# A change to a kernel

A Trainium2 kernel in raw Bass. Each change is traced through the code before it is run; then its result is given, and at the end why.

## The inputs

From the reference program:

~~~python
D_MODEL = 1024
BATCH = 1
SEQ = 2048
DEPTH = 1
MEM_LEN = 256
GLA_HEADS = 4
GLA_DK = D_MODEL // 16
GLA_DV = D_MODEL // 8
GLA_KW = GLA_HEADS * GLA_DK
GLA_WIDTH = GLA_HEADS * GLA_DV
GLA_GATE_RANK = 16
GLA_TAU = 16.0
GLA_CHUNK = 64
CONV_CH = D_MODEL // 4
CONV_WIDTH = 3
XA_HEADS = 4
XA_DH = D_MODEL // 16
XA_WIDTH = XA_HEADS * XA_DH
MIX_WIDTH = GLA_WIDTH + CONV_CH + XA_WIDTH
IN_SIZES = (GLA_KW, GLA_KW, GLA_WIDTH, GLA_WIDTH, GLA_GATE_RANK,
            CONV_CH, CONV_CH, CONV_CH, XA_WIDTH)
IN_COLS = sum(IN_SIZES)
D_FF = 4 * D_MODEL
LN_EPS = 1e-5
RMS_EPS = 1e-6
kernel_name = "hybrid_gla_shortconv_memxattn_deepnorm"
_drawn_inputs = setup_inputs
def setup_inputs(seed: int = 0) -> dict:
    key = jax.random.key(seed)
    ks = jax.random.split(key, 20)
    f32 = jnp.float32
    beta = (8.0 * DEPTH) ** -0.25
    def nrm(k, shape, scale):
        return jax.random.normal(k, shape, f32) * scale
    L = DEPTH
    return {
        "x": jax.random.normal(ks[0], (BATCH, SEQ, D_MODEL), f32),
        "mem": jax.random.normal(ks[1], (BATCH, MEM_LEN, D_MODEL), f32),
        "w_in": nrm(ks[2], (L, D_MODEL, IN_COLS), D_MODEL ** -0.5),
        "w_gate_up": nrm(ks[3], (L, GLA_GATE_RANK, GLA_KW), GLA_GATE_RANK ** -0.5),
        "b_gate": nrm(ks[4], (L, GLA_KW), 0.1),
        "conv_w": nrm(ks[5], (L, CONV_WIDTH, CONV_CH), CONV_WIDTH ** -0.5),
        "gla_norm_g": 1.0 + nrm(ks[6], (L, GLA_DV), 0.02),
        "w_mem_kv": nrm(ks[7], (L, D_MODEL, 2 * XA_WIDTH), D_MODEL ** -0.5),
        "w_out": nrm(ks[8], (L, MIX_WIDTH, D_MODEL), beta * MIX_WIDTH ** -0.5),
        "ln1_g": 1.0 + nrm(ks[9], (L, D_MODEL), 0.02),
        "ln1_b": nrm(ks[10], (L, D_MODEL), 0.02),
        "w_ff1": nrm(ks[11], (L, D_MODEL, D_FF), D_MODEL ** -0.5),
        "w_ff2": nrm(ks[12], (L, D_FF, D_MODEL), beta * D_FF ** -0.5),
        "ln2_g": 1.0 + nrm(ks[13], (L, D_MODEL), 0.02),
        "ln2_b": nrm(ks[14], (L, D_MODEL), 0.02),
    }
def setup_inputs(seed=0):
    import zlib
    import numpy as np
    out = dict(_drawn_inputs(seed))
    spreads = {}
    factors = {'b_gate': 6.1,
     'gla_norm_g': 22.899,
     'ln1_g': 2.734,
     'ln1_b': 2.766,
     'ln2_g': 7.522,
     'ln2_b': 7.883,
     'mem': 3.957,
     'w_mem_kv': 3.886}
    for name, (base, spread) in spreads.items():
        noise = np.random.default_rng([zlib.crc32(name.encode()), seed]).standard_normal(out[name].shape)
        drawn = base * np.exp(spread * noise) if base else spread * noise
        out[name] = __import__('jax').numpy.asarray(drawn.astype(out[name].dtype))
    for name, factor in factors.items():
        out[name] = (out[name] * factor).astype(out[name].dtype)
    return out
~~~

## The kernel

This version passes the check below. Parts that the changes do not touch are left out, as marked.

~~~python
from contextlib import ExitStack
import concourse.bass as bass
from concourse import mybir
F32 = mybir.dt.float32
F32R = mybir.dt.float32r
U8 = mybir.dt.uint8
ALU = mybir.AluOpType
ACT = mybir.ActivationFunctionType
AX_X = mybir.AxisListType.X
P = 128
BLK = 512
CH = 128
# ... lines 13 to 20 left out
RING = 4
# ... lines 22 to 35 left out
def three_products(pe):
    def three(dst, a_hi, a_lo, b_hi, b_lo, first, last, onto=False):
        pe.matmul(dst, a_hi, b_lo, start=first, stop=False, skip_group_check=onto)
        pe.matmul(dst, a_lo, b_hi, start=False, stop=False, skip_group_check=onto)
        return pe.matmul(dst, a_hi, b_hi, start=False, stop=last, skip_group_check=onto)
    return three
def hybrid_layer(nc, x, mem, w_in, w_gate_up, b_gate, conv_w, gla_norm_g, w_mem_kv, w_out,
                 ln1_g, ln1_b, w_ff1, w_ff2, ln2_g, ln2_b, normed, out):
    S, D = x.shape[1], x.shape[2]
    KT = D // P
# ... lines 46 to 48 left out
    HALF = S // 2
    NT = HALF // P
    assert (KT, NBLK, M, DFF) == (8, 4, 256, 4096)
    x_rows = x[0]
    out_rows = out[0]
# ... lines 54 to 72 left out
    with ExitStack() as ctx:
        def sb(name, shape, dt=F32):
            return ctx.enter_context(nc.sbuf_tensor(name, shape, dt))
        def sem(name):
            return ctx.enter_context(nc.semaphore(name))
        raw = sb("raw", [P, RAW, 1024])
        w_hi = sb("w_hi", [P, RING, 1024], F32R)
        w_lo = sb("w_lo", [P, RING, 1024], F32R)
        ident = sb("ident", [P, P])
        eps_ln = sb("eps_ln", [P, 1])
        stats = sb("stats", [P, 4, 2, 6])
        mvar = sb("mvar", [P, 4, 2])
        rstd = sb("rstd", [P, 4])
        nmean = sb("nmean", [P, 4])
        ff = Shared()
        ff.g1_col = sb("g1_col", [P, KT])
        ff.b1_col = sb("b1_col", [P, KT])
        ff.stats = sb("f_stats", [P, NT, 2, 6])
        ff.mvar = sb("f_mvar", [P, NT, 2])
        ff.rstd = sb("f_rstd", [P, NT])
        ff.nmean = sb("f_nmean", [P, NT])
# ... lines 94 to 96 left out
        with ExitStack() as expand:
            def expand_sb(name, shape, dt=F32):
                return expand.enter_context(nc.sbuf_tensor(name, shape, dt))
# ... lines 100 to 109 left out
            with ExitStack() as late:
                ff.x_hi = late.enter_context(nc.sbuf_tensor("x_hi", [P, 4, 7, 512], F32R))
                ff.x_lo = late.enter_context(nc.sbuf_tensor("x_lo", [P, 4, 7, 512], F32R))
            with ExitStack() as early:
                early.enter_context(nc.sbuf_tensor("x_hi_first", [P, 3, 7, 512], F32R))
                x_ops2 = early.enter_context(nc.sbuf_tensor("x_ops2", [P, 1792], F32))
                early.enter_context(nc.sbuf_tensor("x_hi_rest", [P, 1792], F32))
                early.enter_context(nc.sbuf_tensor("x_lo_first", [P, 3, 7, 512], F32R))
                early.enter_context(nc.sbuf_tensor("x_lo_part", [P, 1560], F32))
                x_piece2 = early.enter_context(nc.sbuf_tensor("x_piece2", [P, 1024], F32))
            ff.w_raw = [raw[:, 0, :], raw[:, 1, :], w_b12[:, :], w_b22[:, :]]
            ff.x_piece_of = [x_piece, x_piece2]
            ff.x_ops_of = [ff.x_ops, x_ops2]
        with ExitStack() as contract:
# ... lines 124 to 129 stand in the diff
            ff.g2_row = contract_sb("g2_row", [P, D])
            ff.b2_row = contract_sb("b2_row", [P, D])
        rows = sb("rows", [P, 4, D])
        y_hi = sb("y_hi", [P, KT, BLK], F32R)
        y_lo = sb("y_lo", [P, KT, BLK], F32R)
# ... lines 135 to 172 left out
        main_banks = ctx.enter_context(nc.psum_tensor("main", [P, RING, 512], F32))
        main = [main_banks[:, i, :] for i in range(RING)]
        sc_banks = ctx.enter_context(nc.psum_tensor("sc", [P, 2, 512], F32))
        sc = [sc_banks[:, i, :] for i in range(2)]
        ob = ctx.enter_context(nc.psum_tensor("ob", [P, 512], F32))
        aux = ctx.enter_context(nc.psum_tensor("aux", [P, 512], F32))
        raw_landed = [sem(f"raw_landed{i}") for i in range(RAW)]
        hi_done, lo_done, row_used = sem("hi_done"), sem("lo_done"), sem("row_used")
        main_done = sem("main_done")
        main_free = [sem(f"main_free{i}") for i in range(RING)]
# ... lines 183 to 193 left out
        ln_stats, ln_rstd, ln_out = sem("ln_stats"), sem("ln_rstd"), sem("ln_out")
# ... lines 195 to 200 left out
        ff.banks, ff.main_banks, ff.sc_banks = [sc[0], sc[1], ob, aux], main_banks, sc_banks
        ff.main, ff.xg_banks = main, [[sc[0], sc[1]], [ob, aux]]
        ff.col_landed = sem("col_landed")
        ff.x_piece_landed = [sem(f"x_piece_landed{i}") for i in range(2)]
        ff.xg_done, ff.x_evac, ff.x_sum = sem("xg_done"), sem("x_evac"), sem("x_sum")
        ff.x_hi_done, ff.x_lo_done = sem("x_hi_done"), sem("x_lo_done")
        ff.w1_landed = [sem(f"w1_landed{i}") for i in range(4)]
        ff.w_sum, ff.slot_used = sem("w_sum"), sem("slot_used")
        ff.sem, ff.raw, ff.w_hi, ff.w_lo, ff.ident, ff.eps_ln = sem, raw, w_hi, w_lo, ident, eps_ln
        ff.hi_done, ff.lo_done, ff.row_used = hi_done, lo_done, row_used
        ff.main_free, ff.main_done, ff.stored = main_free, main_done, stored
        ff.first_slot = 28 * NBLK + 4
        ff.h_dram = nc.dram_tensor("h_dram", (2, 7, 16, P, 512), F32, kind="Internal").ap()
        ff.t_dram = nc.dram_tensor("t_dram", (4, 16, P, 512), F32, kind="Internal").ap()
        ff.xop_dram = nc.dram_tensor("xop_dram", (P, 4, 7, 512), F32, kind="Internal").ap()
        block = ctx.enter_context(nc.Block())
        def mixer_blocks_over(eng):
            eng.wait_ge(lo_done, 28 * NBLK)
# ... lines 219 to 249 left out
        def _(sp):
            def load(t, j, source):
                if not (isinstance(t, int) and slot_n(t, j) < RAW):
                    sp.wait_ge(lo_done, slot_n(t, j) - RAW + 1)
                shape = source.shape
                dst = raw[:, j % RAW, :].rearrange("p (k n) -> p k n", k=shape[1])
                sp.dma_start(dst, source).then_inc(raw_landed[j % RAW], 16)
# ... lines 257 to 269 left out
            sp.wait_ge(lo_done, ff.first_slot - 1)
            sp.dma_start(w1_block(ff.w_raw[0]), w1_source(w1_v, 0, 0)).then_inc(ff.w1_landed[0], 16)
            sp.wait_ge(lo_done, ff.first_slot)
            sp.dma_start(w1_block(ff.w_raw[1]), w1_source(w1_v, 0, 1)).then_inc(ff.w1_landed[1], 16)
            sp.wait_ge(row_used, ROWS_USED_B)
            sp.dma_start(w1_block(ff.w_raw[3]), w1_source(w1_v, 0, 3)).then_inc(ff.w1_landed[3], 16)
            sp.wait_ge(row_used, ROWS_USED_B + 1)
            sp.dma_start(w1_block(ff.w_raw[2]), w1_source(w1_v, 0, 2)).then_inc(ff.w1_landed[2], 16)
        @block.gpsimd
        def _(pool):
# ... lines 280 to 289 left out
            pool.memset(eps_ln[:, :], LN_EPS).then_inc(const_done, 1)
# ... lines 291 to 310 left out
            for l, s in enumerate(LEVELS[:6]):
# ... lines 312 to 315 left out
            for l, s in enumerate(LEVELS[:6]):
# ... lines 317 to 328 left out
            def store_normed(t, j):
                pool.wait_ge(ln_out, 4 * (t - 1) + j + 1)
                pool.nop(nofuse=True)
                pool.dma_start(normed[bass.ds(BLK * (t - 1) + P * j, P), :], rows[:, j, :]).then_inc(stored[j], 16)
            def y_low(t, i):
# ... lines 334 to 336 left out
                pool.tensor_tensor(y_lo[:, Y_TILE[i], :], src, y_hi[:, Y_TILE[i], :].bitcast(F32), ALU.subtract
# ... lines 338 to 376 left out
        def _(pe):
            three = three_products(pe)
# ... lines 379 to 385 left out
            def column_quarter(t, j, q):
                if q == 0:
                    pe.wait_ge(lo_done, slot_n(t, j) + 1)
                    pe.wait_ge(main_free[j % 4], turn(t, j))
                hi = w_hi[:, j % RING, :].rearrange("p (k n) -> p k n", k=KT)
                lo = w_lo[:, j % RING, :].rearrange("p (k n) -> p k n", k=KT)
                for k in (2 * q, 2 * q + 1):
                    ins = three(main[j % 4][:, :], hi[:, k, :], lo[:, k, :], xT_hi[:, k, :], xT_lo[:, k, :],
# ... lines 394 to 399 left out
            def row_piece(t, j0, i, c, a_hi, a_lo, kt0):
                j = j0 + i
                if c == 0:
                    pe.wait_ge(lo_done, slot_n(t, j) + 1)
                if i == 0:
                    pe.wait_ge(main_free[c], turn(t, j0))
                hi = w_hi[:, j % RING, :].rearrange("p (k n) -> p k n", k=2)
                lo = w_lo[:, j % RING, :].rearrange("p (k n) -> p k n", k=2)
                tok = slice(P * c, P * c + P)
# ... lines 409 to 427 left out
            def score(t, hp, c):
                tok = slice(CH * c, CH * c + CH)
# ... lines 430 to 454 left out
            def attend(t, hp, c):
                tok = slice(CH * c, CH * c + CH)
# ... lines 457 to 589 left out
            for i in range(2):
                pe.wait_ge(lo_done, i + 1)
                for k in range(KT):
                    hi = w_hi[:, i, P * k:P * k + P]
                    lo = w_lo[:, i, P * k:P * k + P]
                    ins = three(main[i][:, 0:M], hi, lo, xT_hi[:, k, 0:M], xT_lo[:, k, 0:M], k == 0, k == KT - 1)
                ins.then_inc(main_done, 1)
            for i in range(2):
                pe.wait_ge(lo_done, 3 + i)
                for m in range(2):
                    for k in range(4):
                        tok = slice(P * m, P * m + P)
# ... lines 602 to 638 left out
        def _(act):
            def split(t, j):
                act.wait_ge(raw_landed[j % RAW], 16 * (raw_turn(t, j) + 1))
                reuse(act, t, j)
                act.activation(w_hi[:, j % RING, :], raw[:, j % RAW, :], ACT.Copy).then_inc(hi_done, 1)
# ... lines 644 to 647 left out
            def xT_part(n, uses, b, j):
                act.wait_ge(sc_done[b], uses + 1)
                act.activation(xT_hi[:, 4 * b:4 * b + 4, P * j:P * j + P],
                               sc[b][:, :].rearrange("p (k n) -> p k n", k=4), ACT.Copy).then_inc(xt_hi_done, 1)
# ... lines 652 to 660 left out
            def y_part(t, i):
# ... lines 662 to 669 left out
                act.activation(y_hi[:, Y_TILE[i], :], src, ACT.Copy).then_inc(yhi_ready, 1)
            def gate_copy(t, h, steps):
# ... lines 672 to 680 left out
                act.activation(rr[:, h, :], rr[:, h, :], ACT.Ln, bias=ones[:, 0:1]).then_inc(soft_ready, 1)
            def exponentials_q(t, hp):
                act.wait_ge(expo_ready, 4 * t + 2 * hp + 1)
                act.activation(q_lev[:, :, :], q_lev[:, :, :], ACT.Exp, scale=1.0 / TAU).then_inc(exp_ready, 1)
            def exponentials_k(t, hp):
# ... lines 686 to 694 left out
                act.activation(decay_last[:, hp, :], b_last[:, hp, :], ACT.Exp, scale=1.0 / TAU).then_inc(exp_ready, 1)
# ... lines 696 to 699 left out
            def copy_o(t, hp, c):
# ... lines 701 to 703 left out
                act.activation(oT[:, :, CH * c:CH * c + CH], ob[:, 0:2 * CH].rearrange("p (e n) -> p e n", e=2),
                               ACT.Copy).then_inc(ob_free, 1)
# ... lines 706 to 710 left out
            def inverse_rms(t, hp, e):
                use = AUX_USES * t + AUX_GLA + AUX_PAIR * hp + 5 + e
                act.wait_ge(aux_done, use + 1)
                act.activation(rr[:, e, :], aux[:, :], ACT.Ln, scale=1.0 / DV, bias=eps_rms[:, :]).then_inc(aux_free, 1)
                act.wait_ge(aux_free, use + 1)
                act.activation(rr[:, e, :], rr[:, e, :], ACT.Exp, scale=-0.5).then_inc(rms_ready, 1)
            def sigmoid(t, g, steps):
# ... lines 718 to 725 left out
                act.activation(buf, buf, ACT.Exp, scale=-1.0).then_inc(gin_ready, 1)
            def conv_c(t, ch):
# ... lines 728 to 730 left out
                act.activation(gin[:, ch, :], main[j % 4][:, :], ACT.Copy).then_inc(main_free[j % 4], 1)
            def copy_tile(t, j, dst, scale=1.0):
                tile_done(t, j)
                act.activation(dst, main[j % 4][:, :], ACT.Copy, scale=scale).then_inc(main_free[j % 4], 1)
            def normalise(t, c, steps):
                act.wait_ge(ln_stats, 4 * (t - 1) + c + 1)
                steps.mark(act.activation(rstd[:, c:c + 1], mvar[:, c, 1:2], ACT.Ln, bias=eps_ln[:, :]))
                steps.settle()
                steps.mark(act.activation(rstd[:, c:c + 1], rstd[:, c:c + 1], ACT.Exp, scale=-0.5))
                steps.settle()
                steps.mark(act.activation(nmean[:, c:c + 1], nmean[:, c:c + 1], ACT.Copy, scale=rstd[:, c:c + 1]))
                steps.settle()
                act.activation(rows[:, c, :], rows[:, c, :], ACT.Identity, scale=rstd[:, c:c + 1],
                               bias=nmean[:, c:c + 1]).then_inc(ln_out, 1)
            def mixer_block(t, with_out, steps):
# ... lines 746 to 756 left out
                act.activation(lowT, aux[0:2 * RANK, :], ACT.Copy).then_inc(aux_free, 1)
# ... lines 758 to 763 left out
                for j in range(4):
                    act.wait_ge(xmax_ready, 4 * t + j + 1)
                    for e in range(2):
                        act.wait_ge(sc_done[e], SC_USES * t + 2 + SC_XA + 2 * j + 1)
                        for i in range(2):
                            ins = act.activation(xp[:, 2 * i + e, :], sc[e][:, M * i:M * i + M], ACT.Exp,
                                                 bias=xnmax[:, 2 * e + i:2 * e + i + 1],
# ... lines 771 to 773 left out
                    act.activation(xpT[:, 0, :], sc[0][:, :], ACT.Copy).then_inc(sc_free[0], 1)
# ... lines 775 to 786 left out
                    act.activation(xy_raw[:, :, P * j:P * j + P], ob[:, 0:2 * P].rearrange("p (i n) -> p i n", i=2),
                                   ACT.Copy).then_inc(ob_free, 1)
# ... lines 789 to 854 left out
            act.activation(low[:, :, 0:RANK], low_raw, ACT.Copy).then_inc(low_hi_done, 1)
            for i in range(4):
                act.wait_ge(main_done, i + 1)
                if i < 2:
                    act.activation(mkT[:, i, :], main[i][:, 0:M], ACT.Copy).then_inc(main_free[i], 1)
                    split(0, 4 + i)
                else:
                    act.activation(mv[:, i - 2, :], main[i][:, 0:256], ACT.Copy).then_inc(main_free[i], 1)
# ... lines 863 to 901 left out
        def _(dve):
            def split(t, j):
                dve.wait_ge(hi_done, slot_n(t, j) + 1)
                dve.tensor_tensor(w_lo[:, j % RING, :], raw[:, j % RAW, :], w_hi[:, j % RING, :].bitcast(F32),
                                  ALU.subtract).then_inc(lo_done, 1)
# ... lines 907 to 910 left out
            def xT_part(n, b, j):
                dve.wait_ge(xt_hi_done, n + 1)
                dst = (slice(None), slice(4 * b, 4 * b + 4), slice(P * j, P * j + P))
                dve.tensor_tensor(xT_lo[dst], sc[b][:, :].rearrange("p (k n) -> p k n", k=4), xT_hi[dst].bitcast(F32),
                                  ALU.subtract).then_inc(sc_free[b], 1)
# ... lines 916 to 946 left out
            def decayed(t, hp):
# ... lines 948 to 958 left out
                dve.tensor_tensor(k_dec[:, :], k_dec[:, :], kT[:, hp, :], ALU.mult).then_inc(prep_ready, 1)
            def mask_scores(t, hp, c, steps):
# ... lines 961 to 963 left out
                for e in range(2):
                    dve.wait_ge(sc_done[e], use)
                    steps.mark(dve.tensor_scalar(probs[:, CH * e:CH * e + CH], ident[:, :], sc[e][:, 448:449],
                                                 None, ALU.mult))
                steps.settle()
                steps.mark(dve.tensor_copy(level_view(probs[0:64, :], 64)[:, :, 64:128], sc_banks[0:64, :, 384:448]))
                for l, s in enumerate(LEVELS[:6]):
# ... lines 971 to 975 left out
                    if l < 5:
                        steps.mark(dve.copy_predicated(dst, mask, src))
                        continue
                    for e in range(2):
                        dve.copy_predicated(dst[:, e], mask[:, e], src[:, e]).then_inc(sc_free[e], 1)
            def update_state(t, hp, c):
                dve.wait_ge(aux_done, AUX_USES * t + AUX_GLA + AUX_PAIR * hp + 1 + c + 1)
                for e in range(2):
                    r = slice(64 * e, 64 * e + 64)
                    ins = dve.scalar_tensor_tensor(out=state[r, hp, e, :], in0=state[r, hp, e, :],
                                                   scalar=decay_last[r, hp, c:c + 1], in1=aux[r, 0:DV],
                                                   op0=ALU.mult, op1=ALU.add)
                ins.then_inc(aux_free, 1)
            def normalise_o(t, hp):
                for e in range(2):
                    dve.wait_ge(rms_ready, 4 * t + 2 * hp + e + 1)
                    dve.scalar_tensor_tensor(out=oT[:, e, :], in0=oT[:, e, :], scalar=rms_g[:, 0:1], in1=rr[:, e, :],
                                             op0=ALU.mult, op1=ALU.mult).then_inc(on_ready, 1)
            def silu(t, g):
# ... lines 995 to 997 left out
                dve.tensor_tensor(buf, buf, main[j % 4][:, :], ALU.mult).then_inc(main_free[j % 4], 1)
            def y_place(t, i):
                dve.wait_ge(y_ready, 8 * t + max(i - 1, 2))
            def gated(t, g):
# ... lines 1002 to 1005 left out
                dve.tensor_tensor(y_raw[:, i % 2, :], oT[:, g % 2, :], gin[:, use % 2, :], ALU.mult
                                  ).then_inc(yraw_ready, 1)
            def conv_input(t, ch, j, steps):
# ... lines 1009 to 1013 left out
                dve.tensor_tensor(u[:, ch, 2:BLK + 2], gin[:, ch, :], main[j % 4][:, :], ALU.mult
                                  ).then_inc(main_free[j % 4], 1)
            def conv(t, ch, j, steps):
                acc = y_raw[:, ch, :]
# ... lines 1018 to 1020 left out
                steps.mark(dve.tensor_scalar(acc, u[:, ch, 0:BLK], taps[:, ch, 0:1], None, ALU.mult))
                for w in (1, 2):
                    steps.settle()
                    steps.mark(dve.scalar_tensor_tensor(out=acc, in0=u[:, ch, w:w + BLK], scalar=taps[:, ch, w:w + 1],
                                                        in1=acc, op0=ALU.mult, op1=ALU.add))
                steps.settle()
                tile_done(t, j)
                dve.tensor_tensor(acc, acc, main[j % 4][:, :], ALU.mult).then_inc(yraw_ready, 1)
                dve.wait_ge(yraw_ready, 6 * t + 3 * ch + 1)
                dve.tensor_copy(xmax[:, 0:1], main[j % 4][:, 0:1]).then_inc(main_free[j % 4], 1)
            def output_tile(t, j0, half, c):
# ... lines 1032 to 1035 left out
                dve.scalar_tensor_tensor(out=dst, in0=dst, scalar=ALPHA, in1=main[c][:, :],
                                         op0=ALU.mult, op1=ALU.add).then_inc(main_free[c], 1)
            def statistics(t, j0, c, steps):
# ... lines 1039 to 1043 left out
                steps.mark(dve.bn_aggr(mvar[:, c, :], stats[:, c, :, :]))
                steps.settle()
                dve.tensor_scalar(nmean[:, c:c + 1], mvar[:, c, 0:1], -1.0, None, ALU.mult).then_inc(ln_stats, 1)
            def softmax_max(t, j, steps):
# ... lines 1048 to 1052 left out
                dve.tensor_scalar(xnmax[:, :], xmax[:, :], -1.0, None, ALU.mult).then_inc(xmax_ready, 1)
            def softmax_norm(t, j, steps):
# ... lines 1055 to 1058 left out
                for h in range(4):
                    ins = dve.tensor_scalar(xp[:, h, :], xp[:, h, :], xrec[:, h:h + 1], None, ALU.mult)
                ins.then_inc(xp_ready, 1)
            def mixer_block(t, with_out, steps):
                for j in range(4):
# ... lines 1064 to 1067 left out
                    elif not with_out and j in (1, 2):
# ... lines 1069 to 1076 left out
                for j in range(4):
# ... lines 1078 to 1094 left out
                    elif with_out:
                        next_split(t, J_OUT_B + j - 1)
                    elif j >= 2:
# ... lines 1098 to 1167 left out
            dve.tensor_tensor(low[:, :, RANK:2 * RANK], low_raw, low[:, :, 0:RANK].bitcast(F32), ALU.subtract
# ... lines 1169 to 1213 left out
        feed_forward(nc, block, ff, w1_v, w2_rows, normed, out_rows, ln1_g, ln1_b, ln2_g, ln2_b, HALF, NT)
HALF_CHUNKS, CHUNKS, PRODUCTS = 8, 16, 7
EXPAND_SLOTS = PRODUCTS * CHUNKS
X_OF = (0, 4, 5, 3, 1, 2, 6)
X_STEPS = 8
X_PIECES = (2, 5, 8, 11, 14, 17, 20, 25)
PIECE_USE = (0, 0, 1, 1, 2, 2, 3, 4)
KF = 16
# ... lines 1222 to 1228 stand in the diff
    return q % 2 if q < 6 else 0
def w1_source(w1_v, chunk, block):
    f, k = (512 * (chunk % HALF_CHUNKS) + 256 * (block % 2), 4 * (block // 2))
    return w1_v[:, k:k + 4, f:f + 256]
def w1_block(tile):
# ... lines 1234 to 1242 left out
def x_transposes(pe, ff, q):
# ... lines 1244 to 1250 left out
    elif q >= 2:
# ... lines 1252 to 1256 left out
def x_evacuate(act, ff, q):
# ... lines 1258 to 1262 left out
    elif q >= 2:
        act.wait_ge(ff.x_lo_done, q if q >= 7 else q - 1)
    for j in range(2):
        act.wait_ge(ff.xg_done, 2 * q + j + 1)
        act.activation(ops[:, 512 * j:512 * j + 512], banks[j][:, :], ACT.Identity,
                       scale=ff.g1_col[:, 4 * j + kt:4 * j + kt + 1], bias=ff.b1_col[:, 4 * j + kt:4 * j + kt + 1]
                       ).then_inc(ff.x_evac, 1)
def x_sums(dve, ff, q):
# ... lines 1271 to 1273 left out
    dve.tensor_tensor(t1, b12, b11, ALU.subtract).then_inc(ff.x_sum, 1)
    dve.tensor_tensor(b12, b22, b12, ALU.subtract).then_inc(ff.x_sum, 1)
    dve.wait_ge(ff.x_sum, 4 * q + 1)
    dve.tensor_tensor(t2, b22, t1, ALU.subtract).then_inc(ff.x_sum, 1)
    dve.wait_ge(ff.x_sum, 4 * q + 3)
    dve.tensor_tensor(t4, b21, t2, ALU.subtract).then_inc(ff.x_sum, 1)
def x_parts(ff, q):
    kt, tok = q // 2, slice(256 * (q % 2), 256 * (q % 2) + 256)
    ops = ff.x_ops_of[piece_set(q)][:, 0:1792].rearrange("p (o n) -> p o n", o=7)
    return ops, ff.x_hi[:, kt, :, tok], ff.x_lo[:, kt, :, tok]
def x_high(act, ff, q):
    ops, hi, lo = x_parts(ff, q)
# ... lines 1286 to 1288 left out
    act.activation(hi, ops, ACT.Copy).then_inc(ff.x_hi_done, 1)
def x_low(dve, ff, q):
    ops, hi, lo = x_parts(ff, q)
    dve.wait_ge(ff.x_hi_done, q + 1)
    dve.tensor_tensor(lo, ops, hi.bitcast(F32), ALU.subtract).then_inc(ff.x_lo_done, 1)
def slot_tile(ff, m):
# ... lines 1295 to 1304 stand in the diff
        act.wait_ge(ff.w1_landed[b], 16 * (chunk + 1))
    else:
        act.wait_ge(ff.w_sum, 4 * chunk + o)
    if m < 3:
# ... lines 1309 to 1317 stand in the diff
    s14, s2 = ff.s14[:, :], ff.s2[:, :]
    if o == 1:
        dve.wait_ge(ff.w1_landed[1], 16 * (chunk + 1))
        dve.wait_ge(ff.w1_landed[3], 16 * (chunk + 1))
        dve.tensor_tensor(s14, b21, b22, ALU.add).then_inc(ff.w_sum, 1)
    elif o == 2:
# ... lines 1324 to 1326 left out
        dve.wait_ge(ff.w_sum, 4 * chunk + 1)
        dve.tensor_tensor(s2, s14, b11, ALU.subtract).then_inc(ff.w_sum, 1)
    elif o == 3:
        dve.wait_ge(ff.w1_landed[2], 16 * (chunk + 1))
        dve.wait_ge(ff.w_sum, 4 * chunk + 2)
        dve.tensor_tensor(s14, b12, s2, ALU.subtract).then_inc(ff.w_sum, 1)
# ... lines 1333 to 1342 stand in the diff
    g1_row, b1_row, g2_row, b2_row = ff.g1_row, ff.b1_row, ff.g2_row, ff.b2_row
    stats, mvar, rstd, nmean = ff.stats, ff.mvar, ff.rstd, ff.nmean
    z11, z22, z12, z21 = ff.z11, ff.z22, ff.z12, ff.z21
    h_s1, h_s2, h_s4 = ff.h_s1, ff.h_s2, ff.h_s4
    slot_used, lo_done, w_sum = ff.slot_used, ff.lo_done, ff.w_sum
    FIRST = ff.first_slot
    snap_done, z_done, z21_read = sem("snap_done"), sem("z_done"), sem("z21_read")
    relu_step, h_ready, hs_ready = sem("relu_step"), sem("h_ready"), sem("hs_ready")
    h_stored = [sem(f"h_stored{i}") for i in range(PRODUCTS)]
    ff.xop_stored = sem("xop_stored")
    x_back = [sem(f"x_back{i}") for i in range(3)]
    x_back_hi, x_back_lo = sem("x_back_hi"), sem("x_back_lo")
    t_landed, t_step, t_stored = sem("t_landed"), sem("t_step"), sem("t_stored")
    ff.fb_landed = [sem(f"fb_landed{i}") for i in range(4)]
    acc_landed = [[sem(f"acc_landed{hf}_{c}") for c in range(NT)] for hf in range(2)]
# ... lines 1358 to 1364 stand in the diff
    pairs = [ff.sc_banks, ff.main_banks[:, 0:2, :]]
    groups = [ff.banks, ff.main]
    h_tile = [z11, h_s1, h_s2, h_s4, z12, z21, z22]
    X_BACK = [ff.x_piece_of[0][:, :], ff.x_ops[:, 0:1024], ff.x_ops[:, 1024:2048]]
    STATS_ORDER = [0, 1, 2, 3, 4, 5, 6, 7]
    INIT_ORDER = ([(c, 0) for c in range(4)] + [(c, 1) for c in range(4, 8)]
                  + [(c, 1) for c in range(4)] + [(c, 0) for c in range(4, 8)])
    def back_tile(r):
        at, o = (slice(2 * (r % 2), 2 * (r % 2) + 2), X_OF[r // 2])
        raw = X_BACK[r % 3].rearrange("p (k n) -> p k n", k=2)
        return raw, ff.x_hi[:, at, o, :], ff.x_lo[:, at, o, :]
    def acc_tile(hf, p, t):
        c = t if p in (0, 2, 3, 5) else 4 + t
        d = 0 if p in (0, 5, 6) else 1
        return c, d, acc[hf][:, c, 512 * d:512 * d + 512]
    def product_done(hf, p):
        return EXPAND_SLOTS + CONTRACT_SLOTS * hf + KF * (p + 1)
    @block.sync
    def _(sp):
        def store(chunk, p):
            dst = ff.h_dram[chunk // HALF_CHUNKS, p, 2 * (chunk % HALF_CHUNKS):2 * (chunk % HALF_CHUNKS) + 2, :, :]
            sp.dma_start(dst.rearrange("f p n -> p f n"), h_tile[p][:, :, :]).then_inc(h_stored[p], 16)
        def load(hf, p, k):
            s = CONTRACT_SLOTS * hf + KF * p + k
            if s < 4:
                sp.wait_ge(lo_done, FIRST + EXPAND_SLOTS - 2 + max(s - 1, 0))
            else:
                sp.wait_ge(lo_done, FIRST + EXPAND_SLOTS + s - 3)
            dst, landed = ff.w_raw[s % 4], ff.fb_landed[s % 4]
            sp.dma_start(dst[:, 0:512], ff.h_dram[hf, p, k, :, :]).then_inc(landed, 16)
            row = 512 * (k // 2) + P * (k % 2)
            if p in (1, 2, 4, 6):
                t = {1: 0, 2: 1, 4: 2, 6: 3}[p]
                if hf == 0:
                    sp.wait_ge(t_stored, 64 * (k + 1))
# ... lines 1400 to 1403 left out
            sp.dma_start(dst[:, 512:1024], src).then_inc(landed, 16)
        for chunk in range(CHUNKS):
            if chunk > 0:
                sp.wait_ge(h_ready, 4 * chunk)
                store(chunk - 1, 5)
                sp.wait_ge(hs_ready, 4 * chunk)
                store(chunk - 1, 3)
            if chunk + 1 < CHUNKS:
                sp.wait_ge(lo_done, FIRST + PRODUCTS * chunk + 5)
                for b in range(2):
                    sp.dma_start(w1_block(ff.w_raw[b]), w1_source(w1_v, chunk + 1, b)).then_inc(ff.w1_landed[b], 16)
                for b in range(2, 4):
                    sp.wait_ge(lo_done, FIRST + PRODUCTS * chunk + 4 + b)
                    sp.dma_start(w1_block(ff.w_raw[b]), w1_source(w1_v, chunk + 1, b)).then_inc(ff.w1_landed[b], 16)
            else:
                for p in range(PRODUCTS):
                    sp.wait_ge(h_stored[p], 16 * HALF_CHUNKS)
# ... lines 1421 to 1425 left out
            sp.wait_ge(h_ready, 4 * chunk + 2)
# ... lines 1427 to 1429 left out
            sp.wait_ge(hs_ready, 4 * chunk + 1)
            store(chunk, 1)
            sp.wait_ge(h_ready, 4 * chunk + 3)
# ... lines 1433 to 1435 left out
            sp.wait_ge(hs_ready, 4 * chunk + 2)
            store(chunk, 2)
            sp.wait_ge(hs_ready, 4 * chunk + 3)
# ... lines 1439 to 1441 left out
        sp.wait_ge(h_ready, 4 * CHUNKS)
        store(CHUNKS - 1, 5)
        sp.wait_ge(hs_ready, 4 * CHUNKS)
        store(CHUNKS - 1, 3)
        for hf in range(2):
            if hf == 1:
                for p in range(PRODUCTS):
                    sp.wait_ge(h_stored[p], 16 * CHUNKS)
            for p in range(PRODUCTS):
                for k in range(KF):
# ... lines 1452 to 1461 stand in the diff
            q = X_STEPS + chunk
            pool.wait_ge(ff.xg_done, 2 * q)
            load_x_piece(pool, ff, normed, q, 1, 0)
            pool.wait_ge(ff.x_sum, 4 * q + 4)
            kt, tok = chunk // 2, slice(256 * (chunk % 2), 256 * (chunk % 2) + 256)
            pool.dma_start(ff.xop_dram[:, kt, :, tok], ff.x_ops[:, 0:1792].rearrange("p (o n) -> p o n", o=7)
# ... lines 1468 to 1479 left out
        for k in range(KF):
# ... lines 1481 to 1486 left out
            pool.tensor_tensor(t1, b12, b11, ALU.subtract).then_inc(t_step, 1)
            pool.wait_ge(t_step, 4 * k + 1)
            pool.dma_start(ff.t_dram[0, k, :, :], t1).then_inc(t_stored, 16)
            pool.tensor_tensor(t2, b22, t1, ALU.subtract).then_inc(t_step, 1)
            pool.wait_ge(t_step, 4 * k + 2)
            pool.dma_start(ff.t_dram[1, k, :, :], t2).then_inc(t_stored, 16)
            pool.tensor_tensor(b12, b22, b12, ALU.subtract).then_inc(t_step, 1)
            pool.wait_ge(t_step, 4 * k + 3)
            pool.dma_start(ff.t_dram[2, k, :, :], b12).then_inc(t_stored, 16)
            pool.tensor_tensor(b21, b21, t2, ALU.subtract).then_inc(t_step, 1)
            pool.wait_ge(t_step, 4 * k + 4)
            pool.dma_start(ff.t_dram[3, k, :, :], b21).then_inc(t_stored, 16)
        def load_row(dst, src):
            pool.dma_start(dst[:, :], src.to_broadcast([P, dst.shape[1]])).then_inc(row_landed, 16)
        def load_acc(hf, c, slots):
            pool.wait_ge(slot_used, EXPAND_SLOTS + slots)
            pool.dma_start(acc[hf][:, c, :], normed[HALF * hf + P * c:HALF * hf + P * c + P, :]
                           ).then_inc(acc_landed[hf][c], 16)
        pool.wait_ge(slot_used, EXPAND_SLOTS)
# ... lines 1506 to 1509 left out
        pool.wait_ge(row_landed, 16 * 2)
        for row in (g1_row, b1_row):
            pool.tensor_scalar(row[:, :], row[:, :], ALPHA, None, ALU.mult).then_inc(row_scaled, 1)
# ... lines 1513 to 1515 left out
        def init(hf):
            for i, (c, d) in enumerate(INIT_ORDER):
                cols = slice(512 * d, 512 * d + 512)
                pool.wait_ge(acc_landed[hf][c], 16)
                pool.tensor_tensor(acc[hf][:, c, cols], acc[hf][:, c, cols], g1_row[:, cols], ALU.mult
                                   ).then_inc(init_step, 1)
                pool.wait_ge(init_step, 16 * hf + i + 1)
                pool.tensor_tensor(acc[hf][:, c, cols], acc[hf][:, c, cols], b1_row[:, cols], ALU.add
                                   ).then_inc(init_done, 1)
        def finish(hf, c):
            n = NT * hf + c + 1
            pool.wait_ge(ln_out, n)
            pool.tensor_tensor(acc[hf][:, c, :], acc[hf][:, c, :], g2_row[:, :], ALU.mult).then_inc(scale_step, 1)
            pool.wait_ge(scale_step, n)
            pool.tensor_tensor(acc[hf][:, c, :], acc[hf][:, c, :], b2_row[:, :], ALU.add).then_inc(out_ready, 1)
            pool.wait_ge(out_ready, n)
            pool.dma_start(out_rows[HALF * hf + P * c:HALF * hf + P * c + P, :], acc[hf][:, c, :]
                           ).then_inc(out_stored[c], 16)
        init(0)
        for c in range(NT):
            load_acc(1, c, 2 * KF + 2 * c)
        load_row(g2_row, ln2_g)
        load_row(b2_row, ln2_b)
        init(1)
        pool.wait_ge(row_landed, 16 * 4)
        for c in range(NT):
            finish(0, c)
        for c in range(TAIL):
            finish(1, c)
        for c in range(NT):
            pool.wait_ge(out_stored[c], 32 if c < TAIL else 16)
    @block.tensor
    def _(pe):
        three = three_products(pe)
        def expand(chunk):
            a, b = pairs[chunk % 2], pairs[1 - chunk % 2]
            for o in range(PRODUCTS):
                m = PRODUCTS * chunk + o
                n = FIRST + m
                on = b if o in (1, 3, 5) else a
                pe.wait_ge(lo_done, n + 1)
# ... lines 1557 to 1562 left out
                elif o == 1 and chunk == 0:
                    pe.wait_ge(ff.main_free[0], FIRST // 4)
                    pe.wait_ge(ff.main_free[1], FIRST // 4)
                elif o == 1:
                    pe.wait_ge(z21_read, chunk)
                elif o in (2, 3, 4):
                    pe.wait_ge(snap_done, 3 * chunk + o - 1)
                elif o in (5, 6):
                    pe.wait_ge(z_done, 3 * chunk + o - 4)
                hi = w_hi[:, n % RING, :].rearrange("p (k n) -> p k n", k=4)
                lo = w_lo[:, n % RING, :].rearrange("p (k n) -> p k n", k=4)
                for f in range(2):
                    cols = slice(P * f, P * f + P)
                    for kt in range(4):
                        ins = three(on[:, f, :], hi[:, kt, cols], lo[:, kt, cols],
                                    ff.x_hi[:, kt, X_OF[o], :], ff.x_lo[:, kt, X_OF[o], :],
                                    o in STARTS and kt == 0, kt == 3, onto=o not in STARTS)
                ins.then_inc(slot_used, 1)
                if o == 1 and chunk == 1:
                    x_transposes(pe, ff, X_STEPS + 1)
# ... lines 1583 to 1593 stand in the diff
                pe.wait_ge(z_done, 3 * CHUNKS)
            elif hf == 0 and p == 1:
                pe.wait_ge(z21_read, CHUNKS)
                pe.wait_ge(ff.main_free[2], FIRST // 4)
                pe.wait_ge(ff.main_free[3], FIRST // 4)
# ... lines 1599 to 1608 stand in the diff
        for chunk in range(CHUNKS):
            expand(chunk)
        for hf in range(2):
            for p in range(PRODUCTS):
# ... lines 1613 to 1618 stand in the diff
    def _(act):
        def snapshot(chunk, i, src):
            tile, kept = ((z11, h_stored[0]), (z22, h_stored[6]), (z12, h_stored[4]))[i]
            act.wait_ge(slot_used, PRODUCTS * chunk + i + 1)
            if chunk == 0:
                if i > 0:
# ... lines 1625 to 1628 left out
            act.activation(tile[:, :, :], src[:, :, :], ACT.Copy).then_inc(snap_done, 1)
# ... lines 1630 to 1634 left out
        def x_back_high(r):
            raw, hi, lo = back_tile(r)
            act.wait_ge(x_back[r % 3], 16 * (r // 3 + 1))
            act.wait_ge(slot_used, PRODUCTS * (HALF_CHUNKS - 1) + r // 2 + 1)
            act.activation(hi, raw, ACT.Copy).then_inc(x_back_hi, 1)
        def normalise(hf, c):
            act.wait_ge(ln_stats, NT * hf + c + 1)
            act.activation(rstd[:, c:c + 1], mvar[:, c, 1:2], ACT.Ln, bias=eps_ln[:, :]).then_inc(ln_step, 1)
            act.wait_ge(ln_step, 3 * (NT * hf + c) + 1)
            act.activation(rstd[:, c:c + 1], rstd[:, c:c + 1], ACT.Exp, scale=-0.5).then_inc(ln_step, 1)
            act.wait_ge(ln_step, 3 * (NT * hf + c) + 2)
            act.activation(nmean[:, c:c + 1], nmean[:, c:c + 1], ACT.Copy, scale=rstd[:, c:c + 1]
                           ).then_inc(ln_step, 1)
            act.wait_ge(ln_step, 3 * (NT * hf + c) + 3)
            act.activation(acc[hf][:, c, :], acc[hf][:, c, :], ACT.Identity, scale=rstd[:, c:c + 1],
                           bias=nmean[:, c:c + 1]).then_inc(ln_out, 1)
        for chunk in range(CHUNKS):
            a, b = pairs[chunk % 2], pairs[1 - chunk % 2]
            m = PRODUCTS * chunk + 4
# ... lines 1654 to 1682 left out
            act.wait_ge(slot_used, PRODUCTS * chunk + 7)
# ... lines 1684 to 1693 left out
        for hf in range(2):
            for p in range(PRODUCTS):
                for k in range(KF):
                    s = CONTRACT_SLOTS * hf + KF * p + k
                    if s + 4 < 2 * CONTRACT_SLOTS:
                        slot_high(act, ff, EXPAND_SLOTS + s + 4)
                    if hf == 1 and p == 0 and 3 <= k < 11:
                        normalise(0, k - 3)
# ... lines 1702 to 1708 stand in the diff
        def half_statistics(hf, c, d, n):
            nonlocal stats_steps
            dve.wait_ge(fo_free, n)
            dve.bn_stats(stats[:, c, d, :], acc[hf][:, c, 512 * d:512 * d + 512]).then_inc(stats_step, 1)
            stats_steps += 1
        def join_statistics(c):
            nonlocal stats_steps
            dve.wait_ge(stats_step, stats_steps)
            dve.bn_aggr(mvar[:, c, :], stats[:, c, :, :]).then_inc(stats_step, 1)
            stats_steps += 1
            dve.wait_ge(stats_step, stats_steps)
            dve.tensor_scalar(nmean[:, c:c + 1], mvar[:, c, 0:1], -1.0, None, ALU.mult).then_inc(ln_stats, 1)
        def statistics(hf, c, n):
            for d in range(2):
                half_statistics(hf, c, d, n)
            join_statistics(c)
        def completed(chunk, i, src, tile):
            dve.wait_ge(slot_used, PRODUCTS * chunk + 4 + i)
            dve.wait_ge(snap_done, 3 * chunk + 3)
            dve.tensor_tensor(tile[:, :, :], src[:, :, :], tile[:, :, :], ALU.add).then_inc(z_done, 1)
# ... lines 1729 to 1731 left out
        def x_back_low(r):
            raw, hi, lo = back_tile(r)
            dve.wait_ge(x_back_hi, r + 1)
            dve.tensor_tensor(lo, raw, hi.bitcast(F32), ALU.subtract).then_inc(x_back_lo, 1)
        def last_sum(chunk):
# ... lines 1737 to 1739 left out
            dve.tensor_tensor(h_s4[:, :, :], z21[:, :, :], h_s2[:, :, :], ALU.subtract).then_inc(hs_ready, 1)
        def add(hf, p, t):
            c, d, dst = acc_tile(hf, p, t)
            dve.wait_ge(init_done, 16 * hf + INIT_ORDER.index((c, d)) + 1)
            if p in (3, 4, 5):
                dve.wait_ge(fo_free, 4 * (PRODUCTS * hf + p) - 4 * (1 if p == 3 else 3 if p == 4 else 5) + t + 1)
            bank = groups[(hf + p) % 2 if p < 6 else hf][t]
            dve.tensor_tensor(dst, dst, bank[:, :], ALU.add).then_inc(fo_free, 1)
        for chunk in range(CHUNKS):
            a, b = pairs[chunk % 2], pairs[1 - chunk % 2]
            m = PRODUCTS * chunk + 4
# ... lines 1751 to 1766 left out
            if m + 4 < EXPAND_SLOTS:
# ... lines 1768 to 1770 left out
            if m + 5 < EXPAND_SLOTS:
# ... lines 1772 to 1775 left out
            dve.tensor_tensor(h_s1[:, :, :], z12[:, :, :], z22[:, :, :], ALU.add).then_inc(hs_ready, 1)
            low(5)
            if m + 6 < EXPAND_SLOTS:
# ... lines 1779 to 1784 left out
            dve.tensor_tensor(h_s2[:, :, :], h_s1[:, :, :], z11[:, :, :], ALU.subtract).then_inc(hs_ready, 1)
            dve.tensor_tensor(z12[:, :, :], z11[:, :, :], z12[:, :, :], ALU.subtract).then_inc(hs_ready, 1)
            low(6)
        last_sum(CHUNKS - 1)
        for hf in range(2):
            for p in range(PRODUCTS):
                for k in range(KF):
                    s = CONTRACT_SLOTS * hf + KF * p + k
                    if k == 0 and s > 0:
                        h0, p0 = (hf, p - 1) if p else (hf - 1, 6)
                        dve.wait_ge(slot_used, product_done(h0, p0))
                        for t in range(4):
                            add(h0, p0, t)
                    if s + 4 < 2 * CONTRACT_SLOTS:
                        slot_low(dve, ff, EXPAND_SLOTS + s + 4)
                    if hf == 1 and p == 0 and 2 <= k < 10:
                        statistics(0, k - 2, 28)
                    if hf == 1 and p == 6 and k in (1, 2):
                        statistics(1, 2 * k - 2, 52)
# ... lines 1804 to 1820 stand in the diff
    import numpy as _np
    import concourse.bacc as _bacc
    from concourse import mybir as _mybir
    from concourse.bass_utils import run_bass_kernel_spmd as _run
    nc = _bacc.Bacc("TRN2", target_bir_lowering=False, num_devices=1,
# ... lines 1826 to 1831 left out
    B, S, D = inputs["x"].shape
# ... lines 1833 to 1837 left out
~~~

## The check

Each version is built for the chip and then run in the instruction-level simulator with its race detector on. The run must end, and the outputs must be finite and agree with the reference within bounds. A version can fail by a data race, a semaphore race, a deadlock, NaN or inf, wrong values, a read of memory that it has not written, or a refusal by the build. The simulator fills memory that was never written with NaN and refuses most reads of bytes that still belong to an earlier tile. The race detector takes semaphore waits and drains, with what follows from them, as order. Queue order serves between TensorE's matmuls and transposes, except in the row-tile case below; on another engine it does not order a compute instruction's write after an earlier compute instruction's read, whatever the distance. It also counts as data races, when nothing orders them, two engines on one PSUM bank and 32-partition quadrant, reads included; two matmuls from different row tiles of one tiling mode into one bank and quadrant; and two Pool instructions in which different Q7 cores both read or both write the same 16 partitions, the cores being counted from each operand's start partition. A wait on an engine's compute instruction covers its earlier compute instructions. Most reads of SBUF or PSUM bytes last written under another tensor's name are refused, padding included.

## Change 1, to the kernel above

~~~diff
--- before.py
+++ after.py
@@ -124,6 +124,9 @@
             def contract_sb(name, shape, dt=F32):
                 return contract.enter_context(nc.sbuf_tensor(name, shape, dt))
             contract_sb("expand_part", [P, 12288 + 3072])
+            with ExitStack() as at_acc0:
+                ff.held_hi = at_acc0.enter_context(nc.sbuf_tensor("held_hi", [P, 4, 1024], F32R))
+                ff.held_lo = at_acc0.enter_context(nc.sbuf_tensor("held_lo", [P, 4, 1024], F32R))
             ff.acc = [contract_sb("acc0", [P, NT, D]), contract_sb("acc1", [P, NT, D])]
             ff.g1_row = contract_sb("g1_row", [P, D])
             ff.b1_row = contract_sb("b1_row", [P, D])
@@ -1222,7 +1225,8 @@
 CONTRACT_SLOTS = PRODUCTS * KF
 STARTS = (0, 1, 5)
 TAIL = 4
-TAIL_K = 3
+TAIL_K = 8
+LAST_HELD = 2 * CONTRACT_SLOTS - TAIL_K
 def x_late_step(chunk):
     return X_STEPS if chunk == 0 else X_STEPS + 1 + chunk
 def piece_set(q):
@@ -1295,10 +1299,16 @@
     if m >= EXPAND_SLOTS:
         return ff.w_raw[(m - EXPAND_SLOTS) % 4]
     return (ff.w_raw[0], ff.s14[:, :], ff.s2[:, :], ff.s14[:, :], ff.w_raw[1], ff.w_raw[2], ff.w_raw[3])[m % PRODUCTS]
+def slot_place(ff, m):
+    s = m - EXPAND_SLOTS
+    if LAST_HELD <= s < LAST_HELD + 4:
+        return ff.held_hi[:, s - LAST_HELD, :], ff.held_lo[:, s - LAST_HELD, :]
+    n = ff.first_slot + m
+    return ff.w_hi[:, n % RING, :], ff.w_lo[:, n % RING, :]
 def slot_high(act, ff, m):
-    n, chunk, o = ff.first_slot + m, m // PRODUCTS, m % PRODUCTS
+    chunk, o = m // PRODUCTS, m % PRODUCTS
+    s = m - EXPAND_SLOTS
     if m >= EXPAND_SLOTS:
-        s = m - EXPAND_SLOTS
         act.wait_ge(ff.fb_landed[s % 4], 32 * (s // 4 + 1))
     elif o in (0, 5, 6):
         b = {0: 0, 5: 2, 6: 3}[o]
@@ -1309,9 +1319,14 @@
         act.wait_ge(ff.row_used, ROWS_USED_B + m)
     elif m == 3:
         act.wait_ge(ff.main_done, ff.first_slot)
+    elif s >= LAST_HELD + 4:
+        act.wait_ge(ff.slot_used, m - 7)
+    elif s >= LAST_HELD:
+        act.wait_ge(ff.out_stored[s - LAST_HELD], 16)
     else:
         act.wait_ge(ff.slot_used, m - 3)
-    act.activation(ff.w_hi[:, n % RING, :], slot_tile(ff, m), ACT.Copy).then_inc(ff.hi_done, 1)
+    hi, lo = slot_place(ff, m)
+    act.activation(hi, slot_tile(ff, m), ACT.Copy).then_inc(ff.hi_done, 1)
 def slot_sum(dve, ff, m):
     chunk, o = m // PRODUCTS, m % PRODUCTS
     b11, b21, b12, b22 = ff.w_raw
@@ -1333,10 +1348,12 @@
     elif o == 4:
         dve.tensor_tensor(b21, b11, b21, ALU.subtract).then_inc(ff.w_sum, 1)
 def slot_low(dve, ff, m):
-    n = ff.first_slot + m
-    dve.wait_ge(ff.hi_done, n + 1)
-    dve.tensor_tensor(ff.w_lo[:, n % RING, :], slot_tile(ff, m), ff.w_hi[:, n % RING, :].bitcast(F32), ALU.subtract
-                      ).then_inc(ff.lo_done, 1)
+    s = m - EXPAND_SLOTS
+    hi, lo = slot_place(ff, m)
+    dve.wait_ge(ff.hi_done, ff.first_slot + m + 1)
+    if LAST_HELD <= s < LAST_HELD + 4:
+        dve.wait_ge(ff.out_stored[4 + s - LAST_HELD], 16)
+    dve.tensor_tensor(lo, slot_tile(ff, m), hi.bitcast(F32), ALU.subtract).then_inc(ff.lo_done, 1)
 def feed_forward(nc, block, ff, w1_v, w2_rows, normed, out_rows, ln1_g, ln1_b, ln2_g, ln2_b, HALF, NT):
     sem, acc = ff.sem, ff.acc
     w_hi, w_lo, eps_ln = ff.w_hi, ff.w_lo, ff.eps_ln
@@ -1358,7 +1375,7 @@
     row_landed, row_scaled, init_step, init_done = (
         sem("row_landed"), sem("row_scaled"), sem("init_step"), sem("init_done"))
     fo_free, fo_last = sem("fo_free"), sem("fo_last")
-    out_stored = [sem(f"out_stored{c}") for c in range(NT)]
+    ff.out_stored = out_stored = [sem(f"out_stored{c}") for c in range(NT)]
     stats_step, ln_stats, ln_step, ln_out = sem("f_stats_step"), sem("f_ln_stats"), sem("f_ln_step"), sem("f_ln_out")
     scale_step, out_ready = sem("scale_step"), sem("out_ready")
     tail_step, tail_ready, tail_stored = sem("tail_step"), sem("tail_ready"), sem("tail_stored")
@@ -1452,10 +1469,12 @@
                     if hf == 0 and p == 0 and k < 8:
                         continue
                     load(hf, p, k)
-        for i, c in enumerate(range(TAIL, NT)):
-            sp.wait_ge(tail_ready, i + 1)
-            sp.dma_start(out_rows[HALF + P * c:HALF + P * c + P, :], acc[1][:, c, :]).then_inc(tail_stored, 16)
-        sp.wait_ge(tail_stored, 16 * (NT - TAIL))
+        for c in range(TAIL, NT):
+            for d in range(2):
+                cols = slice(512 * d, 512 * d + 512)
+                sp.wait_ge(tail_ready, 2 * (c - TAIL) + d + 1)
+                sp.dma_start(out_rows[HALF + P * c:HALF + P * c + P, cols], acc[1][:, c, cols]).then_inc(tail_stored, 16)
+        sp.wait_ge(tail_stored, 32 * (NT - TAIL))
     @block.gpsimd
     def _(pool):
         for chunk in range(HALF_CHUNKS):
@@ -1583,11 +1602,10 @@
                 elif o == 4 and chunk < HALF_CHUNKS - 1:
                     x_transposes(pe, ff, x_late_step(chunk))
         def piece(hf, p, k, t):
-            n = FIRST + EXPAND_SLOTS + CONTRACT_SLOTS * hf + KF * p + k
+            hi, lo = slot_place(ff, EXPAND_SLOTS + CONTRACT_SLOTS * hf + KF * p + k)
             bank = groups[(hf + p) % 2 if p < 6 else hf][t]
             tok = slice(P * t, P * t + P)
-            return three(bank[:, :], w_hi[:, n % RING, tok], w_lo[:, n % RING, tok],
-                         w_hi[:, n % RING, 512:1024], w_lo[:, n % RING, 512:1024],
+            return three(bank[:, :], hi[:, tok], lo[:, tok], hi[:, 512:1024], lo[:, 512:1024],
                          p in STARTS and k == 0, k == KF - 1, onto=p not in STARTS)
         def contract(hf, p):
             if hf == 0 and p == 0:
@@ -1599,10 +1617,10 @@
             else:
                 pe.wait_ge(fo_free, 4 * (PRODUCTS * hf + p - 1))
             for k in range(KF):
+                if hf == 1 and p == 6 and k >= KF - TAIL_K:
+                    continue
                 n = FIRST + EXPAND_SLOTS + CONTRACT_SLOTS * hf + KF * p + k
                 pe.wait_ge(lo_done, n + 1)
-                if hf == 1 and p == 6 and k >= KF - TAIL_K:
-                    continue
                 for t in range(4):
                     ins = piece(hf, p, k, t)
                 ins.then_inc(slot_used, 1)
@@ -1613,6 +1631,8 @@
                 contract(hf, p)
         for t in range(4):
             for k in range(KF - TAIL_K, KF):
+                if t == 0:
+                    pe.wait_ge(lo_done, FIRST + EXPAND_SLOTS + CONTRACT_SLOTS + KF * 6 + k + 1)
                 ins = piece(1, 6, k, t)
             ins.then_inc(fo_last, 1)
     @block.scalar
@@ -1702,7 +1722,10 @@
                     if hf == 1 and p == 6 and 1 <= k < 5:
                         normalise(1, k - 1)
         for c in range(TAIL, NT):
-            normalise(1, c)
+            act.wait_ge(ln_stats, NT + c + 1)
+            act.activation(rstd[:, c:c + 1], mvar[:, c, 1:2], ACT.Ln, bias=eps_ln[:, :]).then_inc(ln_step, 1)
+            act.wait_ge(ln_step, 3 * (NT + TAIL) + 2 * (c - TAIL) + 1)
+            act.activation(rstd[:, c:c + 1], rstd[:, c:c + 1], ACT.Exp, scale=-0.5).then_inc(ln_step, 1)
     @block.vector
     def _(dve):
         stats_steps = 0
@@ -1804,17 +1827,22 @@
                         statistics(1, 2 * k - 1, 52)
                     if hf == 1 and p == 6 and 5 <= k < 9:
                         half_statistics(1, k - 1, 1, 52)
+        dve.wait_ge(row_landed, 16 * 4)
         for t in range(4):
+            c = TAIL + t
             dve.wait_ge(fo_last, t + 1)
             add(1, 6, t)
-            half_statistics(1, 4 + t, 0, 53 + t)
-            join_statistics(4 + t)
-        dve.wait_ge(row_landed, 16 * 4)
-        for i, c in enumerate(range(TAIL, NT)):
-            dve.wait_ge(ln_out, NT + c + 1)
-            dve.tensor_tensor(acc[1][:, c, :], acc[1][:, c, :], g2_row[:, :], ALU.mult).then_inc(tail_step, 1)
-            dve.wait_ge(tail_step, i + 1)
-            dve.tensor_tensor(acc[1][:, c, :], acc[1][:, c, :], b2_row[:, :], ALU.add).then_inc(tail_ready, 1)
+            half_statistics(1, c, 0, 53 + t)
+            join_statistics(c)
+            dve.wait_ge(ln_stats, NT + c + 1)
+            dve.scalar_tensor_tensor(out=acc[1][:, c, :], in0=acc[1][:, c, :], scalar=nmean[:, c:c + 1],
+                                     in1=g2_row[:, :], op0=ALU.add, op1=ALU.mult).then_inc(tail_step, 1)
+            dve.wait_ge(tail_step, t + 1)
+            dve.wait_ge(ln_step, 3 * (NT + TAIL) + 2 * t + 2)
+            for d in range(2):
+                cols = slice(512 * d, 512 * d + 512)
+                dve.scalar_tensor_tensor(out=acc[1][:, c, cols], in0=acc[1][:, c, cols], scalar=rstd[:, c:c + 1],
+                                         in1=b2_row[:, cols], op0=ALU.mult, op1=ALU.add).then_inc(tail_ready, 1)
 _INS = ["x", "mem", "w_in", "w_gate_up", "b_gate", "conv_w", "gla_norm_g", "w_mem_kv", "w_out",
         "ln1_g", "ln1_b", "w_ff1", "w_ff2", "ln2_g", "ln2_b"]
 def kernel(**inputs):
~~~

### Trace

1. The hunks, in order.
 - Allocation: `held_hi` and `held_lo`, `[P, 4, 1024]` F32R, are opened and closed before `acc0`, so they share its addresses.
 - Constants: `TAIL_K` 3 → 8, and `LAST_HELD`.
 - `slot_place`, `slot_high`, `slot_low`: four slots move to the held tensors, with new waits on `slot_used` (`m - 7`) and on `out_stored`.
 - `ff.out_stored` exposes the existing semaphore list.
 - SP tail: stores become half rows, with `tail_ready` and `tail_stored` recounted.
 - PE: `piece` uses `slot_place`. The `continue` moves before the `lo_done` wait, and that wait moves into the tail.
 - ACT tail: only Ln and Exp remain, with new `ln_step` counts.
 - DVE tail: two `scalar_tensor_tensor` forms on `acc[1]`, with `nmean`, `rstd`, `g2_row`, `b2_row`.

2. Space and aliasing. Each held tensor is 4·1024·4 = 16384 bytes per partition, together 32768. `acc0` is 8·1024·4 = 32768. So `held_hi[:, i]` lies on `acc0[:, i]` and `held_lo[:, i]` lies on `acc0[:, 4 + i]`, with no growth. The held bytes are written by `slot_high` and `slot_low` under the held names and read by DVE and PE under the same names. No read under a foreign name appears.

3. Slot numbers. `CONTRACT_SLOTS` = 7·16 = 112, so `LAST_HELD` = 224 − 8 = 216. Half 1, product 6 starts at 112 + 96 = 208, so k = 8..11 are s = 216..219 (held) and k = 12..15 are s = 220..223 (ring). `first_slot` = 116 and 116 + 112 = 228, a multiple of 4, so s = 220 takes ring slot 0, last used by s = 212. For s = 220, m = 332 and `act.wait_ge(ff.slot_used, m - 7)` waits for 325. Slot s = 212 has m = 324, and its PE group raises `slot_used` to 325. For s = 223 the wait is 328, and the last normal group is k = 7, m = 327, which raises it to 328. The counts meet exactly.
 DVE's write of `w_lo` follows `hi_done`, hence the same `slot_used` wait. DVE's earlier read of `w_hi` for s = 212 precedes `lo_done`, which PE waited for. The ring closes.

4. Could the shortened PE loop hang? ACT runs `slot_high(s + 4)`: s = 216 is made at k = 4 and s = 220 at k = 8, which needs only PE group k = 4. SP loads s = 220 after `lo_done` reaches slot 216, which DVE makes at its own k = 4. PE's tail waits for `lo_done` slot by slot at `t == 0`, and later t read the same operands. Nothing overwrites slots 216..223 afterwards. No cycle.

5. The held writes against `acc0`. Its last users are ACT `normalise(0, c)`, then Pool's two `tensor_tensor` in `finish(0, c)`, then the DMA that reads it and ends `.then_inc(out_stored[c], 16)`. `held_lo` uses `dve.wait_ge(ff.out_stored[4 + s - LAST_HELD], 16)`, that is c = 4..7. Pool runs `finish(1, c)` only `for c in range(TAIL)`, so these semaphores each receive one DMA. Value 16 means that DMA finished, and this half closes.

6. `held_hi` uses `act.wait_ge(ff.out_stored[s - LAST_HELD], 16)`, c = 0..3. These receive two DMAs: `finish(0, c)` and `finish(1, c)`. The final Pool wait shows it: `32 if c < TAIL else 16`. Can the second DMA add to the semaphore before ACT's wait for 16 is met?
 `finish(1, 0)` waits `ln_out` ≥ 9, which ACT raises in `normalise(1, 0)` at half 1, p = 6, k = 1. ACT's wait for `out_stored[0]` is in `slot_high` for s = 216, at k = 4. For c = 1, 2, 3 the normalisation is at k = 2, 3, 4 and the wait at k = 5, 6, 7. So on ACT every wait comes after the instruction that releases the second DMA.

7. Does something order the second DMA after completion of the first? Pool issues `finish(0, 0..7)` and then `finish(1, 0..3)`. Between them its waits are on `ln_out`, `scale_step` and `out_ready`; none is on `out_stored`. The chain to `ln_out` 9 goes through `fo_free` 52, `ln_stats` and `ln_step`, which come from DVE and ACT and none of which observed the store of `acc0`. DVE's waits on `out_stored` are for c ≥ 4 and begin at its k = 4. Before this change only Pool's last loop waited on these semaphores, at the full total.
 Thus both DMAs can be outstanding on `out_stored[0]`. The Trainium skill's DMA page says that two DMAs in flight sharing one semaphore can satisfy a wait for the first by the second's engine completions, and that DMAs on one queue are not ordered in completion. The wait for 16 can therefore be met by 16 from either, or a mixture. This is a semaphore race, and with it the ACT write of `held_hi[:, 0]` is unordered with the DMA read of `acc0[:, 0]`. In time the first store is about ninety slots old, so values would probably survive, but no wait gives that order.

8. ACT tail counts. Twelve `normalise` calls give `ln_step` = 36 = 3·(8 + 4). For c = 4, Ln makes 37, the wait is 37, and Exp makes 38. DVE waits 36 + 0 + 2 = 38. For c = 7 it waits 44, the final total. `rstd` is written by ACT under its own name before DVE reads it.

9. DVE tail. `join_statistics(c)` writes `nmean` with `ln_stats`, and DVE waits `NT + c + 1`: 13 for c = 4, 16 for c = 7. The first form gives (x − mean)·g2, ordered after the statistics reads by the `stats_step` wait inside `join_statistics`. `tail_step` t + 1 then orders the second form, ·rstd + b2. The algebra equals the old normalisation. All operands are SBUF, starting at partition 0, with `[P, 1]` scalars. `row_landed` 64 is waited before `g2_row` is read.

10. SP tail. Half-row (c, d) waits `tail_ready` = 2(c − 4) + d + 1, from 1 to 8, and DVE increments eight times in that order. `tail_stored` receives 8·16 = 128 and is waited at 32·4 = 128. This closes.

11. PE tail banks. p = 6 in half 1 uses `groups[1]`, the same for both parts of the accumulation, with start only where `p in STARTS`. The stop remains at k = 15. Groups t are issued bank by bank as before; only the length changes.

12. Weighing. Counts, space, algebra and liveness hold. The one fault is in step 7: ACT's wait for 16 on `out_stored[0..3]`, semaphores that a second, unordered DMA also increments. The ambiguity is in the program order on every schedule. The data race on `acc0` follows from it and is met only after the wait. The forecast is a semaphore race; the remaining doubt is whether the detector treats two increments from one Pool queue as ordered.

Verdict before the run: it fails with a semaphore race (chance of passing: 17 in 100).

### Result

The version failed with a semaphore race.

~~~text
SemaphoreRace: Pool (I-11426) increments semaphore 218:out_stored0 from 16 to 32 and is not ordered after Activation (I-19036)'s wait for it >= 16, which can be met by Pool (I-11378) (incremented it to 16) and also by this update: on hardware the wait may pass after either.
~~~

## Trying a fix

Step 7 found it: Pool I-11378 and I-11426 are the `out_stored[0]` increments of `finish(0, 0)` and `finish(1, 0)`, and Activation I-19036 is the held slot's wait for 16. Pool must observe the first store before issuing the second, for c = 0 to 3 alike.

~~~diff
--- before.py
+++ after.py
@@ -1544,4 +1544,6 @@
         def finish(hf, c):
             n = NT * hf + c + 1
+            if hf == 1:
+                pool.wait_ge(out_stored[c], 16)
             pool.wait_ge(ln_out, n)
             pool.tensor_tensor(acc[hf][:, c, :], acc[hf][:, c, :], g2_row[:, :], ALU.mult).then_inc(scale_step, 1)
~~~

Each second store is now issued after Pool has seen 16 from the first, so its increment follows the increments that ACT's wait counts. `finish(1, c)` covers c = 0 to 3, and c = 4 to 7 receive one store each. Every wait is for a store already issued, so no cycle appears, and the final 32 still holds. The remaining risk is a hidden fault in the held tensors or the new tail, whose counts and write orders agree on recounting. Chance of passing: 88 in 100.

The patched version passed the check.

The pass confirms that the wait on `out_stored[c]` orders each second store after the first, for c = 0 to 3; the patched version was not run on a chip. It cures the fault and keeps the held tensors and the new tail. It gives up the overlap of the two stores of one c. Set at the head of `finish`, it also holds back half 1's two `tensor_tensor`, where only the store needed it. Pool's own wait is one way to meet the rule, not the only one: a second store ordered after ACT's wait, or given its own semaphore, would meet it too.

## Why change 1 failed

A wait for at least a count is safe from an increment that it did not count if that increment is ordered after the wait or after the increments counted; the detector applies this rule. The earlier kernel had the same two increments on `out_stored[0..3]`, but its printed wait on them was at the full 32, which left no later increment to mistake.

On a chip the Trainium skill's DMA page says two DMAs in flight on one semaphore can satisfy the wait early, so `held_hi` could overwrite `acc0` during its store. With some ninety slots between them that is likely rare; not run.

The trace in hindsight. The forecast was right. Step 7 decided it, with step 6 showing that ACT's wait for s = 216 (k = 4) follows the `normalise(1, 0)` that releases the second DMA (k = 1). The recounts in steps 3, 8 and 10 hold. Step 7's remark that only Pool's last loop waited on these semaphores before rests partly on left-out lines. Step 4 found no cycle without weighing the new `out_stored` waits, but the patched version keeps them and passed. The result settles step 12's doubt: two increments from one Pool queue are not ordered by the queue. The data race on `acc0` that step 12 ranked second was not reported for the patched version.

To carry over. When a change adds a wait at a count below a semaphore's full total, list every increment of it and check that each one that the wait does not count is ordered after the wait or after the increments that it counts; otherwise add one of these orders, for example by making the issuer wait for the earlier DMA first, or give the later increments their own semaphore.
